# A change to a kernel

A Trainium2 kernel in raw Bass. Each change is traced through the code before it is run; then its result is given, and at the end why.

## The inputs

From the reference program:

~~~python
D_MODEL = 1024
BATCH = 1
SEQ = 1024
DEPTH = 2
CHUNK = 64
Q_BLOCK = 128
N_MIXERS = 2
BRANCH_WIDTH = D_MODEL
IN_WIDTH = 4 * BRANCH_WIDTH
SB_HEADS = 16
SB_HEAD_DIM = BRANCH_WIDTH // SB_HEADS
DIFF_HEADS = 8
DIFF_HEAD_DIM = BRANCH_WIDTH // (2 * DIFF_HEADS)
N_DIFF_LAYERS = DEPTH // N_MIXERS
ALIBI_MAX_EXP = 8.0
RMS_EPS = 1e-6
NEG_INF = -1e30
kernel_name = "hybrid_stickbreak_diffattn_adaln_trunk"
_drawn_inputs = setup_inputs
def setup_inputs(seed: int = 0) -> dict:
    key = jax.random.key(seed)
    ks = jax.random.split(key, 12)
    d = D_MODEL
    f = jnp.float32
    x = jax.random.normal(ks[0], (BATCH, SEQ, d), f)
    c = jax.random.normal(ks[1], (BATCH, d), f)
    w_ada = jax.random.normal(ks[2], (DEPTH, d, 3 * d), f) * (0.5 * d ** -0.5)
    b_ada = jax.random.normal(ks[3], (DEPTH, 3 * d), f) * 0.01
    g_pre = 1.0 + 0.1 * jax.random.normal(ks[4], (DEPTH, d), f)
    g_post = 1.0 + 0.1 * jax.random.normal(ks[5], (DEPTH, d), f)
    w_in = jax.random.normal(ks[6], (DEPTH, d, IN_WIDTH), f) * d ** -0.5
    w_out = jax.random.normal(ks[7], (DEPTH, BRANCH_WIDTH, d), f) * BRANCH_WIDTH ** -0.5
    diff_lambda = 0.1 * jax.random.normal(ks[8], (N_DIFF_LAYERS, 4, DIFF_HEAD_DIM), f)
    diff_subln = 1.0 + 0.1 * jax.random.normal(ks[9], (N_DIFF_LAYERS, 2 * DIFF_HEAD_DIM), f)
    return {"x": x, "c": c, "w_ada": w_ada, "b_ada": b_ada, "g_pre": g_pre, "g_post": g_post,
            "w_in": w_in, "w_out": w_out, "diff_lambda": diff_lambda, "diff_subln": diff_subln}
def setup_inputs(seed=0):
    import zlib
    import numpy as np
    out = dict(_drawn_inputs(seed))
    spreads = {}
    factors = {'b_ada': 3.234}
    for name, (base, spread) in spreads.items():
        noise = np.random.default_rng([zlib.crc32(name.encode()), seed]).standard_normal(out[name].shape)
        drawn = base * np.exp(spread * noise) if base else spread * noise
        out[name] = __import__('jax').numpy.asarray(drawn.astype(out[name].dtype))
    for name, factor in factors.items():
        out[name] = (out[name] * factor).astype(out[name].dtype)
    return out
~~~

## The kernel

This version passes the check below. Parts that the changes do not touch are left out, as marked.

~~~python
import math
import concourse.bass as bass
from concourse import mybir
F32 = mybir.dt.float32
F32R = mybir.dt.float32r
BF16 = mybir.dt.bfloat16
I32 = mybir.dt.int32
ALU = mybir.AluOpType
ACT = mybir.ActivationFunctionType
AX = mybir.AxisListType
P = 128
D = 1024
S = 1024
KT = D // P
NT = S // P
HALF = 512
PAIRS = D // P
HD = 64
GW = 2 * P
# ... lines 20 to 26 left out
AHEAD = NT // 2
MULS = 3
GROUP = MULS * KT
KB = 1024
def done(n):
    return CREDIT + 1 + n
# ... lines 33 to 35 left out
def shares(total, weights):
    whole, acc, cut = sum(weights), 0, [0]
    for w in weights:
        acc += w
        cut.append(round(total * acc / whole))
    return list(zip(cut[:-1], cut[1:]))
def schedule(z, qk, v, lags):
    steps = range(len(z))
    def end(parts, group):
# ... lines 45 to 51 left out
def trunk(nc, x, c, w_ada, b_ada, g_pre, g_post, w_in, w_out, diff_lambda, diff_subln, out):
    base = (nc.sbuf_base + 63) // 64 * 64
# ... lines 54 to 89 left out
    at = [204.125]
# ... lines 91 to 109 left out
    m["pm"] = [nc.alloc_psum_tensor(f"bank{i}", [P, HALF], F32) for i in range(8)]
    assert base + at[0] * KB <= nc.sbuf_usable_end, (base + at[0] * KB, nc.sbuf_usable_end)
    proj = [Projection(nc, m, w_in[layer], "sd"[layer]) for layer in range(DEPTH)]
    proj[0].unloaded = 16
    pro = Prologue(nc, m, sb, proj[0], dict(x=x, c=c, w_ada=w_ada, b_ada=b_ada, g_pre=g_pre, g_post=g_post,
                                            diff_lambda=diff_lambda, diff_subln=diff_subln))
    outp = [OutProjection(nc, m, sb, 0, (6, 7, 4, 5, 2, 3, 0, 1))]
# ... lines 117 to 126 left out
class Prologue:
    PIECE = 4 * P
    OPS = KT + 1
    LOW = KT // 2
    LINKS = 3 * 2
    T = ((0, 1), (6, 7), (0, 1), (6, 7), (6, 7), (4, 1), (6, 7), (4, 1))
    WARM = (24, 12)
    ACC = ((3, 4), (0, 1), (6, 7))
# ... lines 135 to 137 left out
        self.nc, self.m, self.proj, self.inputs = nc, m, proj, inputs
# ... lines 139 to 170 left out
        self.hi_done, self.full_done = sem("h_hi_done"), sem("h_full_done")
# ... lines 172 to 203 left out
    def gpsimd(self, pool):
# ... lines 205 to 214 left out
        nc.gpsimd.affine_select(out=m["mask_b"][:, :], in_=m["mask_b"][:, :], compare_op=ALU.is_gt, fill=NEG,
                                base=0, pattern=[[-1, P]], channel_multiplier=1).then_inc(self.consts, 1)
# ... lines 217 to 230 left out
        for (at, n), source in zip(self.ROWS, rows):
# ... lines 232 to 300 left out
    def vector(self, dve):
# ... lines 302 to 321 left out
        def accumulate(n):
            acc, i, first = self.acc[n], 2 * n + 1, self.OPS * n
# ... lines 324 to 344 left out
        def modulate(phase):
            units, first = self.units(phase)
# ... lines 347 to 398 left out
    def tensor(self, pe):
        nc, m = self.nc, self.m
        def turn(t):
# ... lines 402 to 405 left out
            for k in range(KT):
                mm = nc.tensor.transpose(m["pm"][self.T[t][k // 4]][:, k % 4 * P:(k % 4 + 1) * P],
# ... lines 408 to 412 left out
        def row(n, h):
            pe.wait_ge(self.ada_in[2 * n][h], 16)
            for k in range(h * self.LOW, (h + 1) * self.LOW):
                mm = nc.tensor.matmul(self.row[0:1, :], m["cond"][:, k:k + 1], self.ada_w[2 * n][:, k, :],
# ... lines 417 to 419 left out
        def columns(i):
# ... lines 421 to 425 left out
            for j in range(self.LOW):
# ... lines 427 to 431 left out
                mm = nc.tensor.matmul(self.cols[:, at + j:at + j + 1], w, one, start=True, stop=True)
            mm.then_inc(self.cols_done, 1)
        def project(kinds, phase, picked):
            units, first = self.units(phase)
            for n in picked:
# ... lines 437 to 439 left out
                for kind in kinds:
                    if phase == 0 and n == 0:
                        pe.wait_ge(self.proj.lo_done, done(kind))
                    for part in range(MULS):
                        w = (self.w_hi, self.w_hi, self.w_lo)[part][kind]
                        h = (m["h_hi"], m["h_lo"], m["h_hi"])[part]
                        mm = nc.tensor.matmul(m["pm"][self.ACC[kind][half]][:, :], w[:, k, :],
# ... lines 447 to 483 left out
class Modulation:
    def __init__(self, nc, m, layer, tag):
        self.nc, self.m, self.layer = nc, m, layer
        self.hi_done = nc.alloc_semaphore(f"{tag}_h_hi_done")
        self.full_done = nc.alloc_semaphore(f"{tag}_h_full_done")
        self.lo_done = nc.alloc_semaphore(f"{tag}_h_lo_done")
    def columns(self, k):
        return self.m["mul_col"][self.layer][:, k:k + 1], self.m["add_col"][self.layer][:, k:k + 1]
    def scalar(self, act):
        for k in range(KT):
            mul, add = self.columns(k)
            self.nc.scalar.activation(self.m["h_hi"][:, k, :], self.m["y"][:, k, :], ACT.Identity, bias=add,
                                      scale=mul).then_inc(self.hi_done, 1)
    def vector(self, dve):
        for k in range(KT):
            mul, add = self.columns(k)
# ... lines 500 to 509 left out
class Projection:
    def __init__(self, nc, m, w_in, tag):
        self.nc, self.m, self.w_in = nc, m, w_in
        self.bank = m["pm"][6:8]
        self.loaded = [nc.alloc_semaphore(f"{tag}_w_loaded{s}") for s in range(2)]
        self.hi_done = nc.alloc_semaphore(f"{tag}_w_hi_done")
        self.lo_done = nc.alloc_semaphore(f"{tag}_w_lo_done")
# ... lines 517 to 551 left out
    def multiply(self, pe, pair, first, last, modulation=None, freed=None):
        m, nc = self.m, self.nc
        for n in range(first, last):
            group, i = divmod(n, GROUP)
            kind, half = divmod(group, 2)
            k, part = divmod(i, MULS)
            if (modulation and kind == 0) or (freed and kind == 3):
                k, j = divmod(n - 2 * kind * GROUP, 2 * MULS)
                half, part = divmod(j, MULS)
                i = k * MULS + part
            s = kind % 2
            if i == 0:
                if half == 0:
                    pe.wait_ge(self.hi_done, done(4 * pair + kind))
                    pe.wait_ge(self.lo_done, done(4 * pair + kind))
                if kind == 0:
                    pe.wait_ge(self.sz_done, done(2 * (pair - 1) + half))
                else:
                    pe.wait_ge(self.u_done, done(6 * pair + 2 * (kind - 1) + half))
            if modulation and kind == 0 and part == 0:
                modulation.ready(pe, k)
            w = (m["w_hi"], m["w_hi"], m["w_lo"])[part][s]
            h = (m["h_hi"], m["h_lo"], m["h_hi"])[part]
            mm = nc.tensor.matmul(self.bank[half][:, :], w[:, k, :], h[:, k, half * HALF:(half + 1) * HALF],
                                  start=(i == 0), stop=(i == GROUP - 1))
            if i == GROUP - 1:
                mm.then_inc(self.group_done, 1)
            elif freed and kind == 3 and half == 1 and part == MULS - 1 and k % 2:
                mm.then_inc(freed, 1)
    def keep(self, engine, pair, kind, half, pack, bank=None):
        if kind == 0:
            engine.wait_ge(pack.lo_done, done(4 * pair - 1))
            engine.wait_ge(pack.hi_done, done(6 * pair - 1))
            engine.wait_ge(pack.key_lo_done, done(2 * pair - 1))
        engine.wait_ge(self.group_done, done(8 * pair + 2 * kind + half))
        dst = (self.m["uq"], self.m["uk"], self.m["uv"])[kind][:, half * HALF:(half + 1) * HALF]
        bank = bank or self.bank[half]
# ... lines 589 to 593 left out
class Packing:
    def __init__(self, nc, m, tag):
        self.nc, self.m = nc, m
        self.hi_done = nc.alloc_semaphore(f"{tag}_pack_hi_done")
        self.lo_done = nc.alloc_semaphore(f"{tag}_pack_lo_done")
# ... lines 599 to 601 left out
    def hi(self, act, n):
        own, other = self.rows(n % 2)
        src = self.m["uq" if n < 2 else "uk"]
        dst = self.m["q" if n < 2 else "k_hi"][n % 2]
        self.nc.scalar.activation(dst[other if n >= 4 else own, :], src[own, :], ACT.Copy).then_inc(self.hi_done, 1)
    def key_lo(self, dve, pair, h):
        own, _ = self.rows(h)
        dve.wait_ge(self.hi_done, done(6 * pair + 2 + h))
        self.nc.vector.tensor_tensor(self.m["k_lo"][h][own, :], self.m["uk"][own, :],
                                     self.m["k_hi"][h][own, :].bitcast(F32),
                                     ALU.subtract).then_inc(self.key_lo_done, 1)
    def lo(self, dve, pair, n):
# ... lines 614 to 616 left out
        if n < 2:
            dve.wait_ge(self.hi_done, done(6 * pair + n))
            v.tensor_tensor(m["q"][h][other, :], m["uq"][own, :], m["q"][h][own, :].bitcast(F32),
                            ALU.subtract).then_inc(self.lo_done, 1)
# ... lines 621 to 627 left out
class HeadPacking(Packing):
    def hi(self, act, n):
        h, part = divmod(n, 3)
        own, other = self.rows(h)
        src = self.m["uk" if part else "uq"]
        dst = self.m["k_hi" if part else "q"][h]
        self.nc.scalar.activation(dst[other if part == 2 else own, :], src[own, :], ACT.Copy).then_inc(self.hi_done, 1)
    def lo(self, dve, pair, n):
        h, part = divmod(n, 2)
        own, other = self.rows(h)
        m, v = self.m, self.nc.vector
        dve.wait_ge(self.hi_done, done(6 * pair + 3 * h + part))
        if part == 0:
            v.tensor_tensor(m["q"][h][other, :], m["uq"][own, :], m["q"][h][own, :].bitcast(F32),
                            ALU.subtract).then_inc(self.lo_done, 1)
        else:
            v.tensor_tensor(m["k_lo"][h][own, :], m["uk"][own, :], m["k_hi"][h][own, :].bitcast(F32),
                            ALU.subtract).then_inc(self.key_lo_done, 1)
# ... lines 646 to 650 left out
class OutProjection:
    def __init__(self, nc, m, sb, layer, order, before=None):
        self.nc, self.m, self.layer, self.order = nc, m, layer, order
        self.parked = [sb(f"o{layer}_parked{t}", [P, D], F32, 96 + 4 * t) for t in range(AHEAD)]
        self.y_hi = [sb(f"o{layer}_ahead_hi{s}", [P, KT, P], F32R, 112 + 8 * s) for s in range(2)]
        self.y_lo = [sb(f"o{layer}_ahead_lo{s}", [P, KT, P], F32R, 116 - 8 * s) for s in range(2)]
        self.bank = m["pm"][6:8]
        self.low_end = sb(f"o{layer}_low_end", [P, P], F32R, 144)
        if before:
            self.gate_stored, self.weights_in = before.gate_stored, before.weights_in
            self.weights_hi_done, self.weights_lo_done = before.weights_hi_done, before.weights_lo_done
            self.hi_done, self.lo_done, self.product, self.kept = (before.hi_done, before.lo_done, before.product,
                                                                   before.kept)
            self.early_hi, self.early_lo = before.early_hi, before.early_lo
            self.early_product, self.early_kept = before.early_product, before.early_kept
# ... lines 666 to 670 left out
        self.weights_hi_done, self.weights_lo_done = sem("w_hi_done"), sem("w_lo_done")
        self.hi_done, self.lo_done = sem("hi_done"), sem("lo_done")
        self.product, self.kept = sem("product"), sem("kept")
        self.early_hi, self.early_lo = sem("early_hi"), sem("early_lo")
        self.early_product, self.early_kept = sem("early_product"), sem("early_kept")
    def tokens(self, t):
        return slice(self.order[t] * P, self.order[t] * P + P)
# ... lines 678 to 682 left out
                         .rearrange("(k p) f -> p k f", p=P)).then_inc(self.weights_in[k // 2], 16)
    def weights_hi(self, act, k):
        act.wait_ge(self.weights_in[k // 2], 16 * self.layer + 16)
        self.nc.scalar.activation(self.m["wo_hi"][:, k, :], self.m["wo_raw"][:, k, :],
                                  ACT.Copy).then_inc(self.weights_hi_done, 1)
    def weights_lo(self, engine, k):
        engine.wait_ge(self.weights_hi_done, KT * self.layer + k + 1)
# ... lines 690 to 701 stand in the diff
        if t == 0:
            act.wait_ge(pack.lo_done, done(4 * PAIRS - 1))
        elif t >= 2:
            act.wait_ge(self.early_product, self.early(t - 2, 1))
        ks = slice(0, KT - 1)
        self.nc.scalar.activation(self.y_hi[t % 2][:, ks, :], self.m["y"][:, ks, self.tokens(t)],
                                  ACT.Copy).then_inc(self.early_hi, 1)
    def early_split_lo(self, dve, t, pack):
        if t == 0:
            dve.wait_ge(pack.hi_done, done(6 * PAIRS - 1))
        dve.wait_ge(self.early_hi, AHEAD * self.layer + t + 1)
        ks = slice(0, KT - 1)
# ... lines 714 to 775 stand in the diff
        self.nc.scalar.activation(self.parked[t][:, h * HALF:(h + 1) * HALF], self.bank[h][:, :],
                                  ACT.Copy).then_inc(self.early_kept, 1)
    def keep(self, dve, t, h):
# ... lines 779 to 788 stand in the diff
    def __init__(self, groups):
        self.groups = groups
        self.tiles = [(h, 2 * gg + j) for h, gg in groups for j in range(2)]
        self.ch = [len(widths(i)) for _, i in self.tiles]
        self.at = [sum(self.ch[:t]) for t in range(len(self.tiles))]
        self.chunks = sum(self.ch)
    def first(self, h):
        return [head for head, _ in self.tiles].index(h)
def stick_breaking(nc, m, pro, proj, outp, w_out, w_ada, gate_rows):
    TILES = 2 * NT
    LOOP = Order([(h, gg) for h in range(2) for gg in (0, 3, 1, 2)])
    LAST = Order([(0, 3), (0, 2), (1, 3), (1, 2), (0, 1), (1, 1), (0, 0), (1, 0)])
    NCH = LOOP.chunks
    def of(p):
        return LAST if isinstance(p, int) and p == PAIRS - 1 else LOOP
    NB = NCH + 2
    LAG = 3
    VALUES = LAG + 1
    STEPS = TILES + LAG + 1
    GROUPS = 2 * NG
    L, T, O = m["pm"][0:3], m["pm"][3:5], m["pm"][5]
    assert NCH % 3 == 0 and NB % 2 == 0 and LAST.chunks == NCH
# ... lines 811 to 814 left out
    def tiles(p, s, first):
        t = s - LAG
        if t < 0:
            return [] if first else [(p - 1, t + TILES)]
        return [(p, t)] if t < TILES else []
    def groups(p, s, first):
        g, odd = divmod(s - LAG - 2, 2)
        if odd or (first and g < 0):
# ... lines 823 to 835 left out
    WORK = shares(8 * GROUP, [max(0.0, STEP - c) for c in COST])
    END = [next(s for s in range(TILES) if WORK[s][1] >= (g + 1) * GROUP) for g in range(8)]
    Z_AT = [[half for half in range(2) if END[half] == s] for s in range(TILES)] + [[]] * (STEPS - TILES)
    U_AT = [[divmod(g, 2) for g in range(6) if END[2 + g] == s] for s in range(TILES)]
# ... lines 840 to 842 left out
    ADA_AT = {s: k for k, s in enumerate((5, 7, 8, 9, 11, 12, 13, 15))}
    ADA_GROUP = 6
    LAST_Z = shares(2 * GROUP, [1] * 3 + [0] * (STEPS - 3))
    LAST_Z_AT = [[0, 1] if s == 2 else [] for s in range(STEPS)]
    LAST_ADA_AT = {s: k for k, s in enumerate(range(7, 15))}
    LAST_ADA_GROUP = 5
# ... lines 849 to 861 stand in the diff
    turned, hi_done, lo_done = sem("turned"), sem("hi_done"), sem("lo_done")
    o_done, part_done, y_done = sem("o_done"), sem("part_done"), sem("y_done")
    zsig, summed = sem("zsig"), sem("summed")
    ada_in, ada_summed, ada_done, ada_kept = sem("ada_loaded"), sem("ada_summed"), sem("ada_done"), sem("ada_kept")
    chain, gate_turned, gate_kept = sem("chain"), sem("gate_turned"), sem("gate_kept")
    z_freed = sem("z_freed")
    gate_rows_sb = m["vectors"]
    pack = HeadPacking(nc, m, "s")
# ... lines 870 to 881 left out
    def ada_columns(p):
        return 2 * KT if of(p) is LAST else 3 * KT + HALF // P * (p - 1)
# ... lines 884 to 886 left out
    with nc.Block() as block:
        @block.sync
        def _(sp):
# ... lines 890 to 893 left out
            def ada(p, *ks):
                layer, at = (1, (p - 1) * HALF) if not isinstance(p, int) else (0, 2 * D + (0 if p else HALF))
# ... lines 896 to 919 left out
        def _(pe):
            for q in (outp.product, proj.group_done, logits, turned, o_done, ada_done):
                pe.sem_inc(q, CREDIT)
            def score(p, t):
# ... lines 924 to 927 left out
                for n, (k0, w) in enumerate(widths(i)):
                    ch = of(p).at[t] + n
                    bank = L[ch % 3]
                    pe.wait_ge(gates, done(NCH * p + ch - 3))
                    diag = k0 + w == P * (i + 1)
                    nc.tensor.matmul(bank[:, 0:w], qs, m["k_hi"][h][:, k0:k0 + w], start=True, stop=False)
                    mm = nc.tensor.matmul(bank[:, 0:w], qs, m["k_lo"][h][:, k0:k0 + w], start=False, stop=not diag)
                    if diag:
                        mm = nc.tensor.matmul(bank[:, w - P:w], m["ident_b"][:, :], m["mask_b"][:, :],
                                              start=False, stop=True)
                    mm.then_inc(logits, 1)
            def turn(p, t):
# ... lines 940 to 942 left out
                for n, (k0, w) in enumerate(widths(i)):
                    b = batch(p, t) + n
                    pe.wait_ge(lo_done, done(NB * p + b - 2))
                    for j in range(w // P):
                        at = S - P * (i + 1) + k0 + j * P
                        mm = nc.tensor.transpose(T[b % 2][:, j * P:(j + 1) * P], a[:, at:at + P], m["ident"][:, :])
                    mm.then_inc(turned, 1)
            def values(p, g):
# ... lines 951 to 953 left out
                if g == ada_group(p):
                    pe.wait_ge(ada_summed, done(KT * p + KT - 1))
                    for j in range(HALF // P):
                        mm = nc.tensor.matmul(O[:, GW + j:GW + j + 1], m["ada_acc"][:, j * P:(j + 1) * P],
                                              m["ones"][:, 0:1], start=True, stop=True)
                    mm.then_inc(ada_done, 1)
                tiles = 2 * gg + 2
                for j in range(tiles):
                    c0 = P if j == tiles - 1 else 0
                    for w in (m["wt_hi"], m["wt_lo"]):
                        mm = nc.tensor.matmul(O[:, c0:GW], m["v"][h][:, j, :], w[:, j, c0:GW],
                                              start=(j == 0 and w is m["wt_hi"]),
                                              stop=(j == tiles - 1 and w is m["wt_lo"]))
                mm.then_inc(o_done, 1)
            def turn_values(p):
                for b in range(2):
                    pe.wait_ge(proj.u_done, done(6 * p + 4 + b))
                    pe.wait_ge(lo_done, done(value_batch(p, b) - 2))
                    for j in range(4):
                        at = (4 * b + j) * P
                        mm = nc.tensor.transpose(value_bank(p, b)[:, j * P:(j + 1) * P], m["uv"][:, at:at + P],
                                                 m["ident"][:, :])
                    mm.then_inc(turned, 1)
# ... lines 977 to 1125 left out
        def _(dve):
# ... lines 1127 to 1176 left out
            def finish_ada():
# ... lines 1178 to 1185 left out
                dve.wait_ge(ada_kept, done(PAIRS - 1))
# ... lines 1187 to 1197 left out
            def values_lo(p):
                for b in range(2):
# ... lines 1200 to 1204 left out
                    nc.vector.tensor_tensor(m["v"][1][:, js, 0:HD], t3[:, :, HD:P],
                                            m["v"][1][:, js, HD:P].bitcast(F32), ALU.subtract).then_inc(lo_done, 1)
# ... lines 1207 to 1247 left out
        def _(pool):
# ... lines 1249 to 1259 left out
            def pair(p, project):
                for s in range(TILES if project else STEPS):
# ... lines 1262 to 1265 left out
            with pool.Fori(1, PAIRS - 1) as p:
                pair(p, True)
            pair(PAIRS - 1, False)
def differential(nc, m, pro, proj, outp, w_out):
    MAPS = 2
    BCH = [len(widths(t)) for t in range(NT)]
    BAT = [sum(BCH[:t]) for t in range(NT)]
    CAT = [MAPS * b for b in BAT]
    NCH = MAPS * sum(BCH)
    NB = sum(BCH) + 2
    LAG = 2
    STEPS = NT + LAG + 1
    L, T, O = m["pm"][0:3], m["pm"][3:5], m["pm"][5]
    RA = 3
    assert NCH % 3 == 0 and NB % 2 == 0
    def ring(t):
        return t % RA
    EARLY = 2
    Z = shares(2 * GROUP, [1] * EARLY + [0] * (STEPS - EARLY))
    QK = shares(4 * GROUP, [0] * EARLY + [14] + [4 + t for t in range(EARLY + 1, NT)] + [0] * (STEPS - NT))
    V = shares(2 * GROUP, [0] * NT + [1] * (STEPS - NT))
# ... lines 1287 to 1299 stand in the diff
    inverse, inverse_lam, weighted = sem("inverse"), sem("inverse_lam"), sem("weighted")
    turned, hi_done, lo_done = sem("turned"), sem("hi_done"), sem("lo_done")
    o_done, o_kept, o_squared, sum_done = sem("o_done"), sem("o_kept"), sem("o_squared"), sem("sum_done")
    log_done, rs_done, normed, y_done = sem("log_done"), sem("rs_done"), sem("normed"), sem("y_done")
    zsig, z_gated, b_scaled = sem("zsig"), sem("z_gated"), sem("b_scaled")
    dist_done, table, z_freed = sem("dist_done"), sem("table"), sem("z_freed")
    halved, seen = sem("halved"), sem("seen")
    pack = Packing(nc, m, "d")
# ... lines 1308 to 1311 left out
        at = {"max": 0, "neg": 4, "sum": 6, "inv": 8, "lam": 10}[name]
# ... lines 1313 to 1318 left out
    with nc.Block() as block:
        @block.sync
        def _(sp):
            for kind in range(2, 4):
                proj.load(sp, 0, kind)
            with sp.Fori(0, PAIRS - 1) as p:
                for kind in range(4):
                    proj.load(sp, p + 1, kind)
            outp.load_weights(sp, w_out, lambda n: (z_freed, n + 1) if n + 1 < KT // 2
                              else (proj.group_done, done(8 * PAIRS - 1)))
        @block.tensor
        def _(pe):
            for q in (proj.group_done, logits, turned, o_done, sum_done):
                pe.sem_inc(q, CREDIT)
            def score(p, t, n):
# ... lines 1334 to 1336 left out
                for c, (k0, w) in enumerate(widths(t)):
                    ch = CAT[t] + n * BCH[t] + c
                    bank = L[ch % 3]
                    pe.wait_ge(biased, done(NCH * p + ch - 3))
# ... lines 1341 to 1343 left out
            def turn(p, t):
                pe.wait_ge(weighted, done(NT * p + t))
                a = m["a"][ring(t)]
                for n, (k0, w) in enumerate(widths(t)):
                    b = 2 + BAT[t] + n
                    pe.wait_ge(lo_done, done(NB * p + b - 2))
                    for j in range(w // P):
                        at = S - P * (t + 1) + k0 + j * P
                        mm = nc.tensor.transpose(T[b % 2][:, j * P:(j + 1) * P], a[:, at:at + P], m["ident"][:, :])
                    mm.then_inc(turned, 1)
            def values(p, g):
# ... lines 1355 to 1357 left out
                for j in range(tiles):
                    c0 = P if j == tiles - 1 else 0
                    for i, (v, w) in enumerate(((0, "wt_hi"), (0, "wt_lo"), (1, "wt_hi"))):
                        mm = nc.tensor.matmul(O[:, c0:GW], m["v"][v][:, j, :], m[w][:, j, c0:GW],
                                              start=(j == 0 and i == 0), stop=(j == tiles - 1 and i == MULS - 1))
                mm.then_inc(o_done, 1)
# ... lines 1364 to 1368 left out
            def turn_values(p):
                for b in range(2):
                    pe.wait_ge(proj.u_done, done(6 * p + 4 + b))
                    pe.wait_ge(lo_done, done(NB * p + b - 2))
                    for j in range(4):
                        at = (4 * b + j) * P
                        mm = nc.tensor.transpose(T[b][:, j * P:(j + 1) * P], m["uv"][:, at:at + P], m["ident"][:, :])
                    mm.then_inc(turned, 1)
            def project_share(p, s, project, half):
                for of, (f, l), at in ((p, Z[s], 6 * GROUP), (p + 1, QK[s], 0), (p + 1, V[s], 4 * GROUP)):
                    if project or at == 6 * GROUP:
                        mid = f + (l - f) // 2
                        proj.multiply(pe, of, at + (f, mid)[half], at + (mid, l)[half],
                                      freed=None if project else z_freed)
            def pair(p, project):
                for s in range(STEPS):
                    if s == 1:
                        turn_values(p)
                    if s < NT:
# ... lines 1388 to 1394 stand in the diff
                        values(p, s // 2 - 2)
                    if LAG <= s < NT + LAG:
# ... lines 1397 to 1403 stand in the diff
            with pe.Fori(0, PAIRS - 1) as p:
                pair(p, True)
            pair(PAIRS - 1, False)
        @block.scalar
        def _(act):
            for q in (pack.hi_done, expd, hi_done, o_kept, o_squared, log_done, rs_done, zsig, b_scaled,
# ... lines 1410 to 1419 left out
            def scale_second(p, t):
# ... lines 1421 to 1423 left out
                nc.scalar.activation(b, b, ACT.Copy, scale=st[:, lam:lam + 1]).then_inc(b_scaled, 1)
            def keep_u(p, kind, half):
                if kind == 2:
                    act.wait_ge(turned, done(NB * (p - 1) + half))
                proj.keep(act, p, kind, half, pack)
            def weights_hi(p, t):
                for n, (k0, w) in enumerate(widths(t)):
# ... lines 1431 to 1436 left out
                    nc.scalar.activation(dst, T[b % 2][:, 0:w].rearrange("p (j q) -> p j q", q=P),
                                         ACT.Copy).then_inc(hi_done, 1)
            def keep_output(p, g):
# ... lines 1440 to 1446 left out
                nc.scalar.activation(m["sub_o"][g % 2][:, :], O[:, 0:GW], ACT.Copy).then_inc(o_kept, 1)
# ... lines 1448 to 1461 left out
            def values_hi(p):
                for b in range(2):
# ... lines 1464 to 1466 left out
                    nc.scalar.activation(m["v"][0][:, 4 * b:4 * b + 4, :], t3, ACT.Copy).then_inc(hi_done, 1)
            def pack_hi(p, n):
                if n in (0, 2):
                    act.wait_ge(proj.u_done, done(6 * p + n + 1))
                if n == 0:
                    act.wait_ge(logits, done(NCH * p - 1))
# ... lines 1473 to 1527 left out
        def _(dve):
# ... lines 1529 to 1544 left out
            nc.vector.tensor_tensor(lam[:, 0:1], lam[:, 7:8], lam[:, 6:7], ALU.subtract).then_inc(table, 1)
            dve.wait_ge(table, 5)
            nc.vector.tensor_scalar(lam[:, 2:3], lam[:, 0:1], -lam_init, None, ALU.add).then_inc(table, 1)
            nc.vector.tensor_scalar(lam[:, 3:4], lam[:, 1:2], 1.0 - lam_init, None, ALU.mult).then_inc(table, 1)
            dve.wait_ge(table, 7)
            def add_bias(p, t):
                if t == 0:
                    dve.wait_ge(halved, done(p - 1))
                for n in range(MAPS):
# ... lines 1554 to 1556 left out
                    for c, (k0, w) in enumerate(widths(t)):
# ... lines 1558 to 1560 left out
                        dve.wait_ge(logits, done(NCH * p + ch))
                        dve.sem_inc(seen, 1)
                        nc.vector.tensor_tensor_reduce(
                            out=x[:, at:at + w], in0=L[ch % 3][:, 0:w], in1=m["bias"][:, at:at + w], scale=1.0,
                            scalar=-3e38, op0=ALU.add, op1=ALU.max, accum_out=st[:, mx:mx + 1]).then_inc(biased, 1)
                    dve.wait_ge(biased, done(NCH * p + ch))
# ... lines 1567 to 1582 left out
            def combine(p, t):
# ... lines 1584 to 1586 left out
                nc.vector.scalar_tensor_tensor(out=a[:, at:S], in0=a[:, at:S], scalar=st[:, inv:inv + 1],
                                               in1=b[:, at:S], op0=ALU.mult, op1=ALU.add).then_inc(weighted, 1)
            def weights_lo(p, t):
                for n, (k0, w) in enumerate(widths(t)):
# ... lines 1591 to 1594 left out
                    nc.vector.tensor_tensor(m["wt_lo"][:, js, c0:c0 + P],
                                            T[b % 2][:, 0:w].rearrange("p (j q) -> p j q", q=P),
                                            m["wt_hi"][:, js, c0:c0 + P].bitcast(F32),
                                            ALU.subtract).then_inc(lo_done, 1)
            def keep_z(p, half):
                y = m["y"][:, :, :].rearrange("r k t -> r (k t)")[:, bass.ds(p * S + half * HALF, HALF)]
                dve.wait_ge(proj.group_done, done(8 * p + 6 + half))
                nc.vector.tensor_copy(y, proj.bank[half][:, :]).then_inc(proj.sz_done, 1)
# ... lines 1603 to 1606 left out
                                               op0=ALU.mult, op1=ALU.mult).then_inc(z_gated, 1)
            def values_lo(p):
                for b in range(2):
                    dve.wait_ge(hi_done, done(NB * p + b))
                    t3 = T[b][:, :].rearrange("p (j d) -> p j d", d=P)
                    js = slice(4 * b, 4 * b + 4)
                    nc.vector.tensor_tensor(m["v"][1][:, js, :], t3, m["v"][0][:, js, :].bitcast(F32),
# ... lines 1614 to 1621 stand in the diff
                        invert(p, s - 1)
                    if s < NT:
# ... lines 1624 to 1629 stand in the diff
                        values_lo(p)
                    if s == EARLY + 1:
                        z_gate(p)
                    if LAG <= s < NT + LAG:
                        weights_lo(p, s - LAG)
                    if project:
                        if s >= NT:
                            for n in ((0, 1), (2, 3), ())[s - NT]:
                                pack.lo(dve, p + 1, n)
                    for k in () if project else OUT_LO_AT.get(s, ()):
# ... lines 1640 to 1642 left out
            for n in range(4):
                pack.lo(dve, 0, n)
            with dve.Fori(0, PAIRS - 1) as p:
                pair(p, True)
            pair(PAIRS - 1, False)
        @block.gpsimd
        def _(pool):
            for q in (normed, y_done):
                pool.sem_inc(q, CREDIT)
            nc.gpsimd.iota(dist[:, :], pattern=[[-1, S]], base=S - P, channel_multiplier=1).then_inc(dist_done, 1)
# ... lines 1653 to 1662 left out
            def pair(p, project):
                for s in range(STEPS):
# ... lines 1665 to 1674 left out
def project_out(nc, m, sb, sems, layer, outp, source, target, gate_rows, next_proj):
    FRESH = NT - AHEAD
    y_hi = [outp.y_hi[0], sb(f"o{layer}_y_hi", [P, KT, P], F32R, 120)]
    y_lo = [outp.y_lo[0], sb(f"o{layer}_y_lo", [P, KT, P], F32R, 124)]
# ... lines 1679 to 1683 left out
    bank = m["pm"][0:4]
    T = [m["pm"][4:6], m["pm"][6:8]]
    gate_in, loaded, stored = sems["gate_loaded"], sems["x_loaded"], sems["stored"]
    hi_done, lo_done, product = outp.hi_done, outp.lo_done, outp.product
# ... lines 1688 to 1699 left out
    def tokens(n):
        return outp.order[n // 2 + (AHEAD if n % 2 else 0)] * P
# ... lines 1702 to 1707 left out
    def add(engine, n):
        engine.wait_ge(loaded[n % 2], LOADS + 16 * (n // 2) + 16)
        engine.tensor_tensor(res[n % 2][:, :], res[n % 2][:, :], xt[n % 2][:, :], ALU.add).then_inc(added, 1)
    with nc.Block() as block:
        @block.sync
        def _(sp):
# ... lines 1714 to 1717 left out
            sp.dma_start(gate[:, :], gate_rows[layer:layer + 1, :].broadcast_to([P, D])).then_inc(gate_in, 16)
# ... lines 1719 to 1728 left out
        def _(act):
            if next_proj:
                act.sem_inc(next_proj.hi_done, CREDIT)
            def split(j):
                t = AHEAD + j
                if j >= 2:
                    act.wait_ge(product, outp.products(t - 2, 1))
                nc.scalar.activation(y_hi[j % 2][:, :, :], m["y"][:, :, outp.tokens(t)],
                                     ACT.Copy).then_inc(hi_done, 1)
# ... lines 1738 to 1841 left out
        def _(pe):
            def multiply(j):
                pe.wait_ge(lo_done, outp.splits(AHEAD + j))
                for h in range(2):
                    if j >= 2:
                        pe.wait_ge(scaled, 2 * (BEFORE + 2 * (j - 2) + 1) + h + 1)
                    for k in range(KT):
                        for i, (y, w) in enumerate(((y_hi, "wo_hi"), (y_hi, "wo_lo"), (y_lo, "wo_hi"))):
                            mm = nc.tensor.matmul(bank[2 * (j % 2) + h][:, :], y[j % 2][:, k, :],
                                                  m[w][:, k, h * HALF:(h + 1) * HALF],
                                                  start=(k == 0 and i == 0), stop=(k == KT - 1 and i == MULS - 1))
                    mm.then_inc(product, 1)
            def turn(n):
# ... lines 1855 to 1860 left out
                for k in range(KT):
                    mm = nc.tensor.transpose(T[n % 2][k // 4][:, k % 4 * P:(k % 4 + 1) * P],
# ... lines 1863 to 1887 left out
~~~

## The check

Each version is built for the chip and then run in the instruction-level simulator with its race detector on. The run must end, and the outputs must be finite and agree with the reference within bounds. A version can fail by a data race, a semaphore race, a deadlock, NaN or inf, wrong values, a read of memory that it has not written, or a refusal by the build. The simulator fills memory that was never written with NaN and refuses most reads of bytes that still belong to an earlier tile.

## Change 1, to the kernel above

~~~diff
--- before.py
+++ after.py
@@ -690,12 +690,26 @@
         engine.tensor_tensor(self.m["wo_lo"][:, k, :], self.m["wo_raw"][:, k, :],
                              self.m["wo_hi"][:, k, :].bitcast(F32), ALU.subtract).then_inc(self.weights_lo_done, 1)
     def products(self, t, h):
-        return done(2 * (NT * self.layer + t) + h)
+        at = self.SECOND.index(t) if t < AHEAD else t
+        return done(2 * (NT * self.layer + at) + h)
     def splits(self, t):
-        return done(NT * self.layer + t)
-    SOON, LATE = 2 * (KT - 1), KT - 1 + MULS
-    EARLY = 2 * AHEAD * SOON
-    ALL = EARLY + 2 * AHEAD * LATE
+        return done(NT * self.layer + (self.SECOND.index(t) if t < AHEAD else t))
+    HI, LO = 2 * (KT - 1), KT - 1
+    EARLY = 2 * (2 * HI + 2 * (HI + LO))
+    ALL = EARLY + 2 * (2 * MULS + 2 * (LO + MULS))
+    SECOND = (2, 3, 0, 1)
+    def early_at(self, n):
+        if n < 4 * self.HI:
+            return n // (2 * self.HI), n % (2 * self.HI), self.HI
+        n -= 4 * self.HI
+        size = self.HI + self.LO
+        return 2 + n // (2 * size), n % (2 * size), size
+    def late_at(self, n):
+        if n < 4 * MULS:
+            return self.SECOND[n // (2 * MULS)], n % (2 * MULS), MULS
+        n -= 4 * MULS
+        size = self.LO + MULS
+        return self.SECOND[2 + n // (2 * size)], n % (2 * size), size
     def early(self, t, h):
         return 2 * (AHEAD * self.layer + t) + h + 1
     def early_split_hi(self, act, t, pack):
@@ -714,62 +728,78 @@
         self.nc.vector.tensor_tensor(self.y_lo[t % 2][:, ks, :], self.m["y"][:, ks, self.tokens(t)],
                                      self.y_hi[t % 2][:, ks, :].bitcast(F32),
                                      ALU.subtract).then_inc(self.early_lo, 1)
+    def late_bank(self, t):
+        return self.m["pm"][0:2] if self.layer and t % 2 else self.bank
+    def last_row_hi(self, t):
+        return self.y_hi[t][:, KT - 1, :] if t < 2 else self.y_lo[0][:, t - 2, :]
     def last_row_lo(self, t):
-        return self.y_lo[0][:, t, :] if t < AHEAD - 1 else self.low_end[:, :]
+        return self.low_end[:, :] if t == 1 else self.y_lo[0][:, (4, 0, 2, 3)[t], :]
     def split_hi(self, act, t):
-        if t < 2:
-            act.wait_ge(self.early_product, self.early(t + 2, 1))
+        if t < AHEAD:
+            act.wait_ge(self.early_product, self.early(2 if t in (2, 3) else t + 2, 1))
         else:
-            act.wait_ge(self.product, self.products(t - 2, 1))
-        self.nc.scalar.activation(self.y_hi[t % 2][:, :, :], self.m["y"][:, :, self.tokens(t)],
-                                  ACT.Copy).then_inc(self.hi_done, 1)
+            act.wait_ge(self.product, self.products(0, 1))
+        y = self.m["y"]
+        if t in (2, 3):
+            out, src = self.last_row_hi(t), y[:, KT - 1, self.tokens(t)]
+        else:
+            out, src = self.y_hi[t % 2][:, :, :], y[:, :, self.tokens(t)]
+        self.nc.scalar.activation(out, src, ACT.Copy).then_inc(self.hi_done, 1)
     def split_lo(self, dve, t):
         dve.wait_ge(self.hi_done, self.splits(t))
-        y, hi = self.m["y"], self.y_hi[t % 2]
+        y = self.m["y"]
         if t < AHEAD:
             ins = self.nc.vector.tensor_tensor(self.last_row_lo(t), y[:, KT - 1, self.tokens(t)],
-                                               hi[:, KT - 1, :].bitcast(F32), ALU.subtract)
+                                               self.last_row_hi(t).bitcast(F32), ALU.subtract)
         else:
             ins = self.nc.vector.tensor_tensor(self.y_lo[t % 2][:, :, :], y[:, :, self.tokens(t)],
-                                               hi[:, :, :].bitcast(F32), ALU.subtract)
+                                               self.y_hi[t % 2][:, :, :].bitcast(F32), ALU.subtract)
         ins.then_inc(self.lo_done, 1)
-    def multiply(self, pe, first, last, proj):
+    def multiply(self, pe, first, last, proj, scores_read=None):
         for n in range(first, last):
             if n < self.EARLY:
-                t, (h, i) = n // (2 * self.SOON), divmod(n % (2 * self.SOON), self.SOON)
-                k, part = i // 2, (0, 2)[i % 2]
-                begin, end, signal = i == 0, i == self.SOON - 1, self.early_product
-                if n < self.SOON and part == 0:
+                t, i, size = self.early_at(n)
+                h, i = divmod(i, size)
+                lo = i >= self.HI
+                k, part = (i - self.HI, 1) if lo else (i // 2, (0, 2)[i % 2])
+                if n < self.HI and part == 0:
                     pe.wait_ge(self.weights_hi_done, KT * self.layer + k + 1)
-                if begin:
+                if lo and t == 2 and h == 0 and k == 0:
+                    pe.wait_ge(self.weights_lo_done, KT * self.layer + KT)
+                if i == 0:
                     if h == 0:
                         pe.wait_ge(self.early_lo, AHEAD * self.layer + t + 1)
                     if t == 0:
                         pe.wait_ge(proj.sz_done, done(2 * (PAIRS - 1) + h))
                     else:
                         pe.wait_ge(self.early_kept, self.early(t - 1, h))
+                signal = self.early_product
             else:
-                r = n - self.EARLY
-                t, (h, i) = r // (2 * self.LATE), divmod(r % (2 * self.LATE), self.LATE)
-                k, part = (i, 1) if i < KT - 1 else (KT - 1, i - (KT - 1))
-                begin, end, signal = i == 0, i == self.LATE - 1, self.product
-                if r == 0:
-                    pe.wait_ge(self.weights_lo_done, KT * self.layer + KT)
+                t, i, size = self.late_at(n - self.EARLY)
+                h, i = divmod(i, size)
+                k, part = (i, 1) if i < size - MULS else (KT - 1, i - (size - MULS))
+                if n == self.EARLY:
                     pe.wait_ge(self.weights_hi_done, KT * self.layer + KT)
-                if begin:
+                if i == 0:
                     if h == 0:
                         pe.wait_ge(self.lo_done, self.splits(t))
-                    if t == 0:
+                    at = self.SECOND.index(t)
+                    if at == 0:
                         pe.wait_ge(self.early_kept, self.early(AHEAD - 1, h))
+                    elif at == 1 and scores_read:
+                        pe.wait_ge(*scores_read)
                     else:
-                        pe.wait_ge(self.kept, 2 * (AHEAD * self.layer + t - 1) + h + 1)
-            if part == 2:
-                y = self.y_lo[t % 2][:, k, :] if k < KT - 1 else self.last_row_lo(t)
+                        pe.wait_ge(self.kept, 2 * (AHEAD * self.layer + at - (2 if scores_read else 1)) + h + 1)
+                signal = self.product
+            if k == KT - 1:
+                y = self.last_row_lo(t) if part == 2 else self.last_row_hi(t)
             else:
-                y = self.y_hi[t % 2][:, k, :]
+                y = (self.y_lo if part == 2 else self.y_hi)[t % 2][:, k, :]
             w = self.m[("wo_hi", "wo_lo", "wo_hi")[part]]
-            mm = self.nc.tensor.matmul(self.bank[h][:, :], y, w[:, k, h * HALF:(h + 1) * HALF], start=begin, stop=end)
-            if end:
+            bank = self.late_bank(t)[h] if n >= self.EARLY else self.bank[h]
+            mm = self.nc.tensor.matmul(bank[:, :], y, w[:, k, h * HALF:(h + 1) * HALF], start=(i == 0),
+                                       stop=(i == size - 1))
+            if i == size - 1:
                 mm.then_inc(signal, 1)
     def early_keep(self, act, t, h):
         act.wait_ge(self.early_product, self.early(t, h if t < AHEAD - 1 else 1))
@@ -779,10 +809,17 @@
         dve.wait_ge(self.product, self.products(t, h))
         dve.wait_ge(self.early_kept, self.early(t, h))
         parked = self.parked[t][:, h * HALF:(h + 1) * HALF]
-        self.nc.vector.tensor_tensor(parked, self.bank[h][:, :], parked, ALU.add).then_inc(self.kept, 1)
+        self.nc.vector.tensor_tensor(parked, self.late_bank(t)[h][:, :], parked, ALU.add).then_inc(self.kept, 1)
     def ended(self, multiplies, late):
-        size, base = (self.LATE, self.EARLY) if late else (self.SOON, 0)
-        return [[divmod(g, 2) for g in range(2 * AHEAD) if f < base + (g + 1) * size <= l] for f, l in multiplies]
+        base, at = (self.EARLY, self.late_at) if late else (0, self.early_at)
+        found = []
+        for f, l in multiplies:
+            found.append([])
+            for n in range(max(f, base), l if late else min(l, self.EARLY)):
+                t, i, size = at(n - base)
+                if i % size == size - 1:
+                    found[-1].append((t, i // size))
+        return found
 def halves(f, l):
     return (f, (f + l) // 2), ((f + l) // 2, l)
 class Order:
@@ -849,13 +886,13 @@
     GATES_AT = 18
     LAST_LO_AT = {1: 2, 2: 3}
     OUT_HI_AT = {2: (0, 1), 3: (2, 3, 4, 5), 4: (6, 7)}
-    OUT_LO_AT = {8 + k // 2: (k, k + 1) for k in range(0, KT, 2)}
-    EARLY_AT = {4: 0, 6: 1, 8: 2, 10: 3}
-    MULTIPLY = shares(OutProjection.EARLY, [0] * 5 + [1] * 8)
-    MULTIPLY += [(f + OutProjection.EARLY, l + OutProjection.EARLY) for f, l in
-                 shares(OutProjection.ALL - OutProjection.EARLY, [1] * (STEPS - len(MULTIPLY)))]
+    OUT_LO_AT = {5 + k // 2: (k, k + 1) for k in range(0, KT, 2)}
+    EARLY_AT = {4: 0, 5: 1, 7: 2, 9: 3}
+    MULTIPLY = shares(outp.EARLY, [0] * 5 + [2, 2, 2, 2, 3, 3, 3, 3])
+    MULTIPLY += [(f + outp.EARLY, l + outp.EARLY) for f, l in shares(outp.ALL - outp.EARLY, [6, 6, 8, 8, 8, 8, 8])]
+    assert len(MULTIPLY) == STEPS
     EARLY_KEPT, KEPT = outp.ended(MULTIPLY, False), outp.ended(MULTIPLY, True)
-    AHEAD_AT = [{12: (0,), 13: (1,), 15: (2,), 17: (3,), STEPS - 1: (AHEAD,)}.get(s, ()) for s in range(STEPS)]
+    AHEAD_AT = [{12: (2, 3), 14: (0,), 16: (1,), 18: (AHEAD,)}.get(s, ()) for s in range(STEPS)]
     def sem(name):
         return nc.alloc_semaphore("s_" + name)
     logits, gates, scanned, weighted = sem("logits"), sem("gates"), sem("scanned"), sem("weighted")
@@ -1287,13 +1324,13 @@
     Z_AT, U_AT, SPLIT_AT = schedule(Z, QK, V, (2, 1, 1))
     LAST_Z_AT = [[0, 1] if s == EARLY - 1 else [] for s in range(STEPS)]
     OUT_HI_AT = {1: (0, 1), 2: (2, 3, 4, 5), 3: (6, 7)}
-    OUT_LO_AT = {5 + k // 2: (k, k + 1) for k in range(0, KT, 2)}
+    OUT_LO_AT = {2 + k // 2: (k, k + 1) for k in range(0, KT, 2)}
     EARLY_AT = {4: 0, 5: 1, 6: 2, 7: 3}
-    MULTIPLY = shares(OutProjection.EARLY, [0] * 4 + [1, 2, 2, 2, 1])
-    MULTIPLY += [(f + OutProjection.EARLY, l + OutProjection.EARLY) for f, l in
-                 shares(OutProjection.ALL - OutProjection.EARLY, [1] * (STEPS - len(MULTIPLY)))]
+    MULTIPLY = shares(outp.EARLY, [0] * 4 + [14, 28, 28, 42, 28])
+    MULTIPLY += [(f + outp.EARLY, l + outp.EARLY) for f, l in shares(outp.ALL - outp.EARLY, [24, 28])]
+    assert len(MULTIPLY) == STEPS
     EARLY_KEPT, KEPT = outp.ended(MULTIPLY, False), outp.ended(MULTIPLY, True)
-    AHEAD_AT = [{9: (0, 1), 10: (2, 3, AHEAD)}.get(s, ()) for s in range(STEPS)]
+    AHEAD_AT = [{9: (2, 3, 0), 10: (1, AHEAD)}.get(s, ()) for s in range(STEPS)]
     def sem(name):
         return nc.alloc_semaphore("d_" + name)
     logits, biased, negmax, expd = sem("logits"), sem("biased"), sem("negmax"), sem("expd")
@@ -1388,7 +1425,8 @@
                         score(p, s, 0)
                     project_share(p, s, project, 0)
                     if not project:
-                        outp.multiply(pe, *(halves(*MULTIPLY[s])[0] if MULTIPLY[s][0] else (0, 0)), proj)
+                        outp.multiply(pe, *(halves(*MULTIPLY[s])[0] if MULTIPLY[s][0] else (0, 0)), proj,
+                                      (biased, done(NCH * PAIRS - 1)))
                     if s < NT:
                         score(p, s, 1)
                     if s >= 4 and s % 2 == 0:
@@ -1397,7 +1435,8 @@
                         turn(p, s - LAG)
                     project_share(p, s, project, 1)
                     if not project:
-                        outp.multiply(pe, *(halves(*MULTIPLY[s])[1] if MULTIPLY[s][0] else MULTIPLY[s]), proj)
+                        outp.multiply(pe, *(halves(*MULTIPLY[s])[1] if MULTIPLY[s][0] else MULTIPLY[s]), proj,
+                                      (biased, done(NCH * PAIRS - 1)))
                     if s >= 4 and s % 2 == 0:
                         sum_squares(p, s // 2 - 2)
             proj.multiply(pe, 0, 0, 6 * GROUP, modulation)
@@ -1614,8 +1653,6 @@
                                             ALU.subtract).then_inc(lo_done, 1)
             def pair(p, project):
                 for s in range(STEPS):
-                    if s in EARLY_AT and not project:
-                        outp.early_split_lo(dve, EARLY_AT[s], pack)
                     for t in () if project else AHEAD_AT[s]:
                         outp.split_lo(dve, t)
                     if 1 <= s <= NT:
@@ -1624,6 +1661,8 @@
                         add_bias(p, s)
                     if 1 <= s <= NT:
                         combine(p, s - 1)
+                    if s in EARLY_AT and not project:
+                        outp.early_split_lo(dve, EARLY_AT[s], pack)
                     for half in (Z_AT if project else LAST_Z_AT)[s]:
                         keep_z(p, half)
                     if s == 1:
~~~

### Trace

1. The hunks, in order.
 - `products`/`splits`: first four tiles renumbered through `SECOND = (2, 3, 0, 1)`. `SOON`/`LATE` become `HI`, `LO`, `early_at`, `late_at`.
 - New `late_bank` (pm[0:2] for odd t in layer 1) and `last_row_hi`; new slots in `last_row_lo`; new waits in `split_hi`.
 - `multiply`: wo_lo products of tiles 2 and 3 move into the early part; a `scores_read` wait is added.
 - `keep` reads `late_bank`; `ended` is rewritten.
 - Stick: OUT_LO_AT 8..11 becomes 5..8; EARLY_AT, MULTIPLY and AHEAD_AT change.
 - Differential: OUT_LO_AT 5..8 becomes 2..5; MULTIPLY and AHEAD_AT change; PE passes `(biased, done(NCH * PAIRS - 1))`; DVE's `early_split_lo` moves behind `combine`.

2. Counts. HI = 14, LO = 7. EARLY = 2*(28+42) = 140 and ALL - EARLY = 2*(6+20) = 52. `early_at`: n 0..55 are tiles 0,1 in groups of 14; 56..139 are tiles 2,3 in groups of 21. `late_at`: 0..11 are tiles 2,3 in groups of 3; 12..51 are tiles 0,1 in groups of 10. Per tile the products are 14+7+3 = 24 or 14+10 = 24, that is 3*8. For a group of 3, `size - MULS` is 0, so i = 0,1,2 gives k = 7, parts 0,1,2. Nothing is lost or doubled.

3. Share lengths. Stick: 5+8 entries, then 7, is 20 = STEPS; weights sum to 20, so 14 four times and 21 four times; late 6,6,8,8,8,8,8 sums to 52. Differential: 9+2 = 11 = STEPS; early sums to 140, late to 52. The asserts hold.

4. Is y_hi overwritten while still needed? `split_hi(0)` rewrites y_hi[0] after `early(2, 1)`, the last early reader. Late tile 2 reads only k = 7, from `y_lo[0][:, 0]`. `split_hi(1)` waits `early(3, 1)`. Tile 4 waits `products(0, 1)`, order index 2; late tile 1 uses y_hi[1], which tile 4 does not touch. Closed.

5. The slots in y_lo[0] are hi 0 and 1 (tiles 2, 3), lo 2, 3, 4 (tiles 2, 3, 0); tile 1's lo is `low_end`. They are distinct. The first write waits `early(2, 1)`, the end of y_lo[0]'s early reads. `split_lo(4)` rewrites y_lo[0] behind product of tile 0, which follows tiles 2 and 3 on PE; the Trainium skill's TensorE page says matmuls complete in program order. parked[3] at 108 KiB shares bytes with y_lo[1]; `early_keep` for t = 3 waits `early(3, 1)`, and no late group reads y_lo[1].

6. Semaphore order. AHEAD_AT issues 2,3,0,1,4 in both kernels, matching `splits`. PE produces late groups in that order, matching `products`. `ended` walks the same functions, so DVE keeps them in that order too.

7. Are banks reused safely? In layer 0, at >= 1 waits kept 2*(at-1)+h+1, the preceding tile's half. In layer 1, tile 2 uses pm[6:8]; tile 3 uses pm[0:2] after all `biased`, so DVE has finished reading L. Tile 0 waits kept 2*(4+0)+h+1, tile 2's half; tile 1 waits 2*(4+1)+h+1, tile 3's half. Each names the former occupant of its bank. The `sum_squares` bank is not printed; printed users of pm[0:2] are scores only, ended by s = 7, while late work begins at s = 9.

8. Weight readiness. The first wo_lo read is n = 70, tile 2, h 0, k 0, with a wait for all eight. wo_hi k 0..6 are waited for in the first group; k = 7 at n = EARLY. In stick, n = 70 falls in s = 9 and OUT_LO ends at s = 8. In the differential it opens s = 7 and OUT_LO ends at s = 5. Does writing wo_lo earlier hit live bytes? `weights_lo` waits `weights_hi_done`, which follows the load gated by `z_freed` or the last z group in the differential. wo_lo's address is left out, so the aliasing cannot be settled beyond that.

9. Does the differential deadlock around the moved `early_split_lo`? s = 4: tile 0 starts in PE's second part, since MULTIPLY[4][0] is 0, after `score(p, s, 1)`, so DVE's `add_bias(4)` can finish first. s = 5: (14, 42) splits at 28 and tile 1 starts in the second half. s = 6: (42, 70) splits at 56; tile 2 starts second. s = 7: (70, 112) splits at 91; tile 3 starts at 98. Each follows both scores, so add_bias is fed. `combine` also needs ACT's scaling; ACT's step order is left out, but a cycle would need `early_keep` ahead of that scaling, which no printed line shows.

10. A new same-step dependence: tile 2 h 0 ends at n = 76 in s = 7, and tile 3 h 0 at n = 98 in the same step waits its `early_kept`. ACT needs product (2, 0) only; `turn(5)` precedes this multiply on PE, so ACT's weights work is fed either way. (2, 1) ends at 97, before tile 3. No cycle.

11. Late steps, differential. s = 9 runs 0..23: tile 2, tile 3, tile 0 h 0 and two products of h 1. Tile 0 at 12 is in the second half and waits tile 2's kept; DVE may do weights_lo(7) first, but `turn(7)` is already issued. s = 10 runs (24, 38): tile 0 h 1 ends at 31, tile 1 at 32 needs `split_lo(1)`, which DVE issues ahead of `split_lo(4)`; that one waits `products(0, 1)`, already reachable. Closed.

12. Late steps, stick. Tiles 2,3 split at s = 12, needed at s = 13 and 14; tile 0 split at 14, needed at 15; tile 1 split at 16, needed at 17; tile 4 at 18 follows product (0, 1) at s = 17. `early_keep(3, 0)` in s = 11 waits a group in s = 12: the old cuts of 14 put that group at s = 12 too. `low_end` at 144 KiB is now written one step sooner, at 16 against 17; its former tenant is left out. PE's late tile 1 reads it after `lo_done`.

13. Weighing. No printed line yields a certain fault. The riskiest new access is tile 3's write into pm[0:2] while score banks were shared with DVE, closed by `pe.wait_ge(*scores_read)`. Unprinted residues are the earlier wo_lo and low_end writes and ACT's step order. The forecast is a pass.

Verdict before the run: it passes the check (chance of passing: 75 in 100).

### Result

The version passed the check. It also gave the right result on a Trainium2 chip.

## Why change 1 passed

A near version deadlocked:

~~~text
DeadlockException: Deadlock detected!
simulate(): machine quiescent with 7 timeline(s) still parked — deadlock:
  Core 0: PE waits for DVE, DVE waits for PE.
  The program has branches, so an instruction said to be still to come may never run.
  Core 0: PE is stuck at I-6669 (EventSemaphore, just before kernel.py:800): o_early_lo (Sem170) is 6 and must be >= 7. DVE I-8198 (TensorTensor, kernel.py:728) would add 1, but comes 8 instructions after I-8188, where DVE is stuck; 1 more instruction would add to it.
[cut]
~~~

From that version to this one:

~~~diff
--- before.py
+++ after.py
@@ -1327,5 +1327,5 @@
     OUT_LO_AT = {2 + k // 2: (k, k + 1) for k in range(0, KT, 2)}
     EARLY_AT = {4: 0, 5: 1, 6: 2, 7: 3}
-    MULTIPLY = shares(outp.EARLY, [0] * 4 + [14, 28, 35, 42, 21])
+    MULTIPLY = shares(outp.EARLY, [0] * 4 + [14, 28, 28, 42, 28])
     MULTIPLY += [(f + outp.EARLY, l + outp.EARLY) for f, l in shares(outp.ALL - outp.EARLY, [24, 28])]
     assert len(MULTIPLY) == STEPS
~~~

In `differential`, DVE issues `early_split_lo` at s = 6 only after `add_bias` and `combine`. `add_bias(6)` waits for the logits of both maps, and PE issues `score(p, s, 1)` only after the first half of `outp.multiply`. So tile 2, which `early_at` starts at n = 56, must not start in that first half.

The line that keeps this right is `shares(outp.EARLY, [0] * 4 + [14, 28, 28, 42, 28])`. Its cuts are 0, 14, 42, 70, 112, 140. `halves(42, 70)` splits at 56, so n = 56 opens the second half, after `score(p, s, 1)`.

The near version's weights `[14, 28, 35, 42, 21]` give s = 6 the range (42, 77), split at 59. PE then reaches n = 56 ahead of the second score and waits for `AHEAD * self.layer + t + 1` = 4 + 2 + 1 = 7. The message shows exactly this: `o_early_lo` is 6 and must be at least 7, and the DVE TensorTensor that would add 1 comes 8 instructions after the stuck I-8188. I-8188 is likely the logits wait in `add_bias`; the message says only that DVE waits for PE.

The rule comes from the code's wait cycle and the message: each engine runs its own stream in order, and neither wait can be met.

The trace in hindsight. The forecast was right. Step 9 decided it: it put the s = 6 split at 56 and tile 2 in the second half, after both scores, which is what the near version breaks.

Step 2: "Per tile the products are 14+7+3 = 24" is false; 24 is one half of a tile, and a tile has 48.
Step 11: "s = 10 runs (24, 38)" is false; the step runs 24 to 51, and (24, 38) is only its first half.

Steps 7, 8, 9 and 12 left points on unprinted lines: the `sum_squares` bank, `wo_lo`'s address, ACT's order, and the former tenant of `low_end`. The simulator pass settles these for the checker, and the chip gave the right result.

To carry over. When matmul work is cut into shares and halves placed between two score calls, compute at which n each tile first waits. Check that it falls after every score that the other engine must consume before it signals that tile, above all when the signalling call has moved behind that consumer.
